# A change to a kernel

A Trainium2 kernel in raw Bass. Each change is traced through the code before it is run; then its result is given, and at the end why.

## The inputs

From the reference program:

~~~python
D_MODEL = 1024
BATCH = 1
SEQ = 512
DEPTH = 2
GRID_W = 64
CTX_LEN = 256
D_FF = 4 * D_MODEL
N_MOD = 6
MLA_HEADS = 8
QK_NOPE = 64
QK_ROPE = 32
QK_DIM = QK_NOPE + QK_ROPE
V_DIM = 64
MLA_WIDTH = MLA_HEADS * V_DIM
Q_LORA = 256
KV_LORA = 128
AXIS_DIM = QK_ROPE // 2
ROPE_THETA = 10000.0
Q_BLOCK = 128
SM_SCALE = 1.0 / math.sqrt(QK_DIM)
CONF_WIDTH = 256
CONF_K = 31
SC_WIDTH = 256
SC_K = 3
MIX_WIDTH = MLA_WIDTH + CONF_WIDTH + SC_WIDTH
Q_END = Q_LORA
KV_START = Q_END
KV_END = KV_START + KV_LORA
ROPE_END = KV_END + QK_ROPE
CONF_END = ROPE_END + 2 * CONF_WIDTH
IN_WIDTH = CONF_END + 3 * SC_WIDTH
EPS = 1e-6
DN_HEADS = 4
DN_DK = 128
DN_DV = 128
DN_CONV = 4
DN_CHUNK = 64
DN_WIDTH = DN_HEADS * DN_DV
POOL_WINDOWS = (2, 4, 8, 16)
POOL_GROUP = 128
POOL_WIDTH = POOL_GROUP * len(POOL_WINDOWS)
SA_HEADS = 4
SA_HEAD_DIM = 128
SA_WIDTH = SA_HEADS * SA_HEAD_DIM
IDX_HEADS = 4
IDX_DIM = 64
TOPK_MAX = 256
NORM_EPS = 1e-6
N_BRANCH = 3
BRANCH_WIDTH = 512
def setup_inputs(seed=0):
    out = dict(first_inputs(seed))
    for name, value in second_inputs(seed + 1).items():
        if name != "x":
            out[name + "_2"] = value
    return out
def setup_inputs(seed=0):
    import zlib
    import numpy as np
    out = dict(_drawn_inputs(seed))
    spreads = {}
    factors = {'g_q': 7.514,
     'conf_dw_b': 5.848,
     'conf_ln_g': 3.876,
     'conf_ln_b': 8.0,
     'norm_g_2': 3.262,
     'gate_b_2': 8.0,
     'dn_onorm_2': 8.0,
     'q_norm_2': 8.0,
     'k_norm_2': 8.0}
    for name, (base, spread) in spreads.items():
        noise = np.random.default_rng([zlib.crc32(name.encode()), seed]).standard_normal(out[name].shape)
        drawn = base * np.exp(spread * noise) if base else spread * noise
        out[name] = jnp.asarray(drawn.astype(out[name].dtype))
    for name, factor in factors.items():
        out[name] = (out[name] * factor).astype(out[name].dtype)
    return out
~~~

## The kernel

This version passes the check below. Parts that the changes do not touch are left out, as marked.

~~~python
import math
from contextlib import ExitStack
import numpy as np
import concourse.bass as bass
from concourse import mybir
L = 2
NH, QD = 8, 96
BIG = 1.0e30
SMALL = -3.0e38
MARK = -3.3e38
SM1 = 1.0 / math.sqrt(96.0)
SM2 = 128.0 ** -0.5
# ... lines 13 to 88 left out
def constants():
# ... lines 90 to 116 left out
    both = np.concatenate([ar, ac], 1)
# ... lines 118 to 127 left out
    def matmul(self, o, l, r, **k):
        COUNT[0] += 2 if l.dtype == mybir.dt.float32 else 1
        return self.e.matmul(o, l, r, **k)
# ... lines 131 to 137 left out
class Engine:
    def __init__(self, eng, sem, chain, task):
        self.eng, self.sem, self.chain, self.seen, self.task = eng, sem, chain, {}, task
    def wait(self, *toks):
        for t in toks:
            if t is None:
                continue
            if isinstance(t, list):
                self.wait(*t)
                continue
            sem, value = t
            if self.seen.get(sem.name, 0) < value:
                self.seen[sem.name] = value
                self.eng.wait_ge(sem.h, value)
    def __call__(self, make, *waits):
        self.wait(*waits)
        if self.chain:
            self.wait(self.last())
# ... lines 156 to 159 left out
    def quiet(self, make, *waits):
        self.wait(*waits)
        make(self.eng)
    def dma(self, make, sem, *waits):
        self.wait(*waits)
# ... lines 165 to 167 left out
    def last(self):
        return (self.sem, self.sem.n) if self.sem.n else None
# ... lines 170 to 202 left out
def program(nc, a_wbig, a_wmod, a_x, a_ctx, a_cv, a_cols1, a_cols2, a_rows2, a_const, a_out, stop=None):
    f32, f32r = mybir.dt.float32, mybir.dt.float32r
    ALU, ACT, AX = mybir.AluOpType, mybir.ActivationFunctionType, mybir.AxisListType
# ... lines 206 to 211 left out
    with ctx:
# ... lines 213 to 218 left out
        def sb(shape, dt=f32, stack=None):
# ... lines 220 to 222 left out
            for e_ in (V, A, G, S):
                e_.wait(*toks)
# ... lines 225 to 227 left out
        V, A, G, P, S = (Engine(e, sem(n), n in ("s_v", "s_a", "s_g"), task) for e, n in ((nc.vector, "s_v"), (nc.scalar, "s_a"), (nc.gpsimd, "s_g"),
                                                        (nc.tensor, "s_p"), (nc.sync, "s_s")))
        P.eng = Px(P.eng)
        X = sb([128, 4, 1024])
# ... lines 232 to 263 left out
        def pair():
            sm = task[0].small
            n = next(n for n in sm if n % 2 == 0 and n + 1 in sm and not busy[n] and not busy[n + 1])
            sm.remove(n)
            sm.remove(n + 1)
            sm += [n, n + 1]
# ... lines 270 to 275 left out
        def bank():
            sm = task[0].small
            n = next(n for n in sm if not busy[n])
            sm.remove(n)
            sm.append(n)
            busy[n] = True
            return BK[n], n, list(bfree[n])
        def free_bank(n, *toks):
            busy[n] = False
            bfree[n] = list(toks)
# ... lines 286 to 293 stand in the diff
                due += ratio
                while left and due >= 1.0:
                    due -= 1.0
                    task[0] = side
                    left = next(other, "end") != "end"
                task[0] = main
            task[0] = side
            side.small, side.spare = list(range(4, 8)), None
            if left:
                run(other)
            task[0] = main
            main.small = [4, 5, 6, 7]
            for k_, v_ in side.lasts.items():
                main.lasts[k_] = max(main.lasts.get(k_, v_), v_, key=lambda t: t[1])
# ... lines 308 to 313 left out
        def load_rest():
            for dst, src in ((XC[:, :, :], a_ctx), (cols2[:, :, :], a_cols2), (rows2[:, :, :], a_rows2),
                             (X[:, :, :], a_x)):
# ... lines 317 to 337 left out
        def release_raw(u, *toks):
            raw_free[u % NR] = list(toks)
            released.add(u)
# ... lines 341 to 345 left out
        def split(u):
# ... lines 347 to 353 left out
            t2 = G(lambda e: e.tensor_tensor(lo, raw, hi.bitcast(f32), ALU.subtract), parts[u], t1, w_free[s])
# ... lines 355 to 362 left out
        fill = {"work": iter(()), "rate": 0.0, "due": 0.0}
        def tick():
            fill["due"] += fill["rate"]
            while fill["due"] >= 1.0:
                fill["due"] -= 1.0
                next(fill["work"], None)
        def start_fill(work, rate):
            fill.update(work=work, rate=rate, due=0.0)
            next(work)
        def gap(n):
            if task[0] is main:
                for _ in range(n):
                    next(fill["work"], None)
        def end_fill():
            run(fill["work"])
            fill["rate"] = 0.0
        later = []
        def defer(f):
            later.append(f)
# ... lines 382 to 384 left out
        def gemm(key, mode, act, T, tiles, w, evac, ready):
# ... lines 386 to 389 left out
            for kh in range(tiles // 2):
# ... lines 391 to 397 left out
                for k in range(2):
                    kk = 2 * kh + k
                    P.wait(t1, t2, ready[kk] if isinstance(ready, dict) else ready)
                    for b in range(nb):
                        if kk == 0:
                            P.wait(gfree[task[0].gb[b]])
                        for n, (wp, ap) in enumerate(((hi3, aH), (hi3, aL), (lo3, aH))):
                            if mode == "TM":
                                lhs, rhs = ap[:, kk, 128 * b:128 * b + 128], wp[:, k, :]
                                out = GB[b][:, 0:w]
                            else:
                                lhs, rhs = wp[:, k, 128 * b:128 * b + 128], ap[:, kk, 0:T]
                                out = GB[b][:, 0:T]
                            first, final = kk == 0 and n == 0, kk == tiles - 1 and n == 2
                            def mm(e, out=out, lhs=lhs, rhs=rhs, first=first, final=final):
                                return e.matmul(out, lhs, rhs, start=first, stop=final)
# ... lines 414 to 427 left out
        def rstd(out, ss, n, inv, eps, *waits):
            t = V(lambda e: e.tensor_scalar(out, ss, inv, eps, ALU.mult, ALU.add), *waits)
            return G(lambda e: e.tensor_tensor(out, out, half[:, 0:n], ALU.pow), t)
        def sumsq(src, junk, out, *waits):
            return A(lambda e: e.activation(junk, src, ACT.Square, accum_out=out), *waits)
        t0 = G(lambda e: e.memset(half[:, :], -0.5))
        for e_ in (V, A, G, P):
            e_.wait(loaded)
        P.wait(t0)
# ... lines 437 to 440 left out
        def fence():
            toks = list(task[0].lasts.values())
            for e_ in (V, A, G, P):
                e_.wait(*toks)
        s_mod = [sem(f"s_mod{n}") for n in range(16)]
        modtok = {}
        def modulation(i, slots, lo, hi):
            sc = scope()
            ring = [sb([128, 8, 128], stack=sc) for _ in range(slots)]
            rows = [sb([2, 128], stack=sc) for _ in range(2)]
            free, used = [None] * slots, [None, None]
            got = {}
            bm = c1("b_mod", i)
            def load(j):
                if j < hi:
                    n = j % slots
                    src = a_wmod[(48 * i + j) * 131072:(48 * i + j + 1) * 131072].rearrange("(p n) -> p n", p=128)
                    dst = ring[n][:, :, :].rearrange("p k n -> p (k n)")
                    got[j] = S.dma(lambda e: e.dma_start(dst, src), s_mod[n], free[n])
            def turn(j, a):
                rw = rows[j % 2]
                B, bn, w0 = bank()
                P.wait(a, w0)
                used[j % 2] = P(lambda e: e.transpose(B[:, 0:2], rw[:, :], ident[0:2, 0:2]))
                t = A(lambda e: e.activation(MODS[i][:, j, :], B[:, 0:2], ACT.Identity, bias=bm[:, j:j + 1]),
                      used[j % 2])
                free_bank(bn, t)
                derived(i, j, t)
            for j in range(lo, lo + slots):
                load(j)
            yield
            for j in range(lo, hi):
                W, rw = ring[j % slots], rows[j % 2]
                B, bn, w0 = bank()
                P.wait(got[j], scv_ready, w0)
                for k in range(8):
                    def mm(e, k=k):
                        return e.matmul(B[0:2, 0:128], SCV[:, k, :], W[:, k, :], start=(k == 0), stop=(k == 7))
                    tok = P(mm) if k == 7 else P.quiet(mm)
                a = A(lambda e: e.activation(rw[:, :], B[0:2, 0:128], ACT.Copy), tok, used[j % 2])
                free_bank(bn, a)
                free[j % slots] = tok
                if j > lo:
                    turn(j - 1, last)
                    load(j - 1 + slots)
                last = a
                yield
            turn(hi - 1, last)
            sc.close()
# ... lines 490 to 500 left out
        def first_modulation():
# ... lines 502 to 505 left out
            got, free = {}, [None] * 16
# ... lines 507 to 514 left out
            for g in range(6):
                B, bn, w0 = bank()
                P.wait(scv_ready, w0)
                for j in range(4 * g, 4 * g + 4):
                    P.wait(got[j])
# ... lines 520 to 529 left out
                P.wait(a, w0)
# ... lines 531 to 540 left out
        def store_split(src, k, dst, tmp_free, *waits):
            h, l = dst
            t1 = V(lambda e: e.tensor_copy(h, src), *waits)
            t2 = G(lambda e: e.tensor_tensor(l, src, h.bitcast(f32), ALU.subtract), t1, *waits)
            return [t1, t2]
        def prep(x, nt, scale, shift, stk, afree):
            T = 128 * nt
            A.wait(afree)
# ... lines 549 to 557 left out
            tm = [sb([128, T], stack=stk) for _ in range(2)]
            xfree, tfree = [None, None], [[], []]
            ready = {}
            for k in range(8):
# ... lines 562 to 566 left out
                P.wait(a, w0)
# ... lines 568 to 577 left out
                else:
                    e1 = A(lambda e: e.activation(f[:, :], B[:, 0:T], ACT.Identity, bias=shift(k),
                                                  scale=scale(k)), tok, tfree[k % 2])
# ... lines 581 to 585 left out
        def row_of(col, stk, *waits):
            row = sb([128, 1024], stack=stk)
            Q, qn, w0 = pair()
            P.wait(w0, *waits)
            P.wait(modtok[0], modtok.get(1))
            for j in range(8):
                tok = P(lambda e: e.matmul(Q[:, 128 * j:128 * j + 128],
                                           col[:, j:j + 1].to_broadcast([128, 128]), ident, start=True, stop=True))
# ... lines 594 to 596 left out
        def residual(x, y, nt, row, trow, stk, ready):
# ... lines 598 to 603 left out
            tr = rstd(r, task[0].st[:, 0:nt], nt, 1.0 / 1024, 1e-6, tk)
            for t in range(nt):
                a = V(lambda e: e.scalar_tensor_tensor(y[:, t, :], y[:, t, :], r[:, t:t + 1], row[:, :],
                                                       ALU.mult, ALU.mult), tr, trow)
                V(lambda e: e.tensor_tensor(x[:, t, :], x[:, t, :], y[:, t, :], ALU.add), a)
        def rotate(dst, p1, p2, co, si, tmp, waits):
            d1, d2 = dst
            ta, tb, tc, td = tmp
            a = V(lambda e: e.tensor_tensor(ta, p1, co, ALU.mult), *waits)
            b = V(lambda e: e.tensor_tensor(tb, p2, si, ALU.mult))
            c = G(lambda e: e.tensor_tensor(tc, p2, co, ALU.mult), *waits)
            d = G(lambda e: e.tensor_tensor(td, p1, si, ALU.mult))
            u = V(lambda e: e.tensor_tensor(d1, ta, tb, ALU.subtract), a, b, c, d)
            return [u, V(lambda e: e.tensor_tensor(d2, tc, td, ALU.add), c, d)]
        def transposes(out, srcs, waits):
            P.wait(*waits)
            for j, (o, s_) in enumerate(zip(out, srcs)):
                f = (lambda e, o=o, s_=s_: e.transpose(o, s_, ident))
                if j < len(srcs) - 1:
                    P.quiet(f)
                else:
                    return P(f)
        def attention1(qtm, ktm, Vb, nk, nt, Z8, stk, finish, aside):
# ... lines 627 to 630 left out
            sm = task[0].st
# ... lines 632 to 636 left out
            def load_head(h, last):
# ... lines 638 to 642 left out
                got, at = [eq], eq
                for k0 in range(0, nk, 4):
# ... lines 645 to 651 left out
                    got.append(at)
                if h < 2:
                    for k0 in range(0, nk, 4):
# ... lines 655 to 659 left out
                        got.append(at)
                free_pair(qn, [at, eq])
                kq[h] = got
            def logits(u):
                h, t = divmod(u, nt)
                b, n, m = h % 2, u % 3, u % 2
                Q, qn, w0 = pair()
                P.wait(w0, kq[h])
                for j in range(2):
                    c0, cn = j * nh, min(nh, nk * 128 - j * nh)
                    tok = P(lambda e: e.matmul(Q[:, 512 * j:512 * j + cn], QT[b][:, 128 * t:128 * t + 128],
                                               KT[b][:, c0:c0 + cn], start=True, stop=True))
                free_h[b] = [tok]
# ... lines 673 to 679 stand in the diff
            def turned(u, job):
                Q, qn, te, rs, ri = job
                n, m = u % 3, u % 2
                tn = V(lambda e: e.reciprocal(ri, rs), te)
                tok = transposes([Q[:, 128 * j:128 * j + 128] for j in range(nk)],
                                 [PP[m][:, 128 * j:128 * j + 128] for j in range(nk)], [te])
                free_p[m] = tok
# ... lines 687 to 691 left out
            def valued(u, job):
# ... lines 693 to 695 left out
                P.wait(ev)
# ... lines 697 to 705 left out
            P.wait(A.last(), V.last(), G.last())
# ... lines 707 to 723 left out
        def mix1(i, s, x, nt, Z8, qtm, ktm, Vb, zT, zsc, last_ctx):
            T = 128 * nt
# ... lines 726 to 735 left out
            yield from gemm("zt", "TM", (AH, AL), T, 8, 416, ev_z, ready)
# ... lines 737 to 740 left out
            for t in range(nt):
                sumsq(z[:, t, 0:256], J[:, :], task[0].st[:, t:t + 1], A.last())
                tk = sumsq(z[:, t, 256:384], J[:, 0:128], task[0].st[:, 4 + t:5 + t], A.last())
# ... lines 744 to 746 left out
            a = rstd(rr[:, 0:nt], task[0].st[:, 0:nt], nt, 1.0 / 256, 1e-6, tk, V.last())
            b = rstd(rr[:, 4:4 + nt], task[0].st[:, 4:4 + nt], nt, 1.0 / 128, 1e-6, tk, V.last())
# ... lines 749 to 754 left out
            for j in range(3):
# ... lines 756 to 761 left out
                zr.append(A(lambda e: e.activation(zT[:, j, 0:T], B[:, 0:T], ACT.Copy, scale=sc), tok))
                free_bank(bn, zr[-1])
            kr = z[:, 0:nt, 384:416]
            if rope:
                kv = kr.rearrange("p t (h a c) -> p t h a c", h=2, a=2)
                tmp = [sb([128, nt, 2, 8], stack=sub) for _ in range(4)]
# ... lines 768 to 773 left out
            if not last_ctx:
# ... lines 775 to 780 left out
                rt = [sb([128, 8, 2, 8], stack=sub2) for _ in range(4)]
                U = sb([128, 2, T + 30], stack=sub2)
                H2 = sb([128, 2, T + 2], stack=sub2)
                for c in range(2):
                    G(lambda e: e.memset(U[:, c, 0:15], 0.0))
                    tz = G(lambda e: e.memset(U[:, c, T + 15:T + 30], 0.0))
# ... lines 787 to 807 left out
                for c in range(2):
                    G(lambda e: e.memset(H2[:, c, 0:1], 0.0))
                    tz = G(lambda e: e.memset(H2[:, c, T + 1:T + 2], 0.0))
# ... lines 811 to 833 left out
            if not last_ctx:
                us = [use("wq"), use("wq")]
                Wq = [RAW[u % NR][:, 0:768].rearrange("p (k n) -> p k n", k=2) for u in us]
                for t in range(nt):
                    Q, qn, w0 = pair()
                    P.wait(parts[us[0]], parts[us[1]], w0, zr)
# ... lines 840 to 857 left out
            for t in range(nt):
                Q, qn, w0 = pair()
                P.wait(parts[u], w0, zr)
# ... lines 861 to 879 left out
            def put(src, c0, t, *waits):
                B, bn, w0 = bank()
                tok = transposes([B[:, 128 * c:128 * c + 128] for c in range(4)],
                                 [src[:, 128 * c:128 * c + 128] for c in range(4)], [w0, *waits])
# ... lines 884 to 926 left out
            def finish(t, o):
                src = at[:, t, :]
                B, bn, w0 = bank()
                ss, rr_ = cst[:, t, 13:14], cst[:, t, 14:15]
# ... lines 931 to 957 left out
        def mlp(i, s, x, nt):
            T = 128 * nt
# ... lines 960 to 967 left out
            for g in range(4):
# ... lines 969 to 979 left out
                for hf in range(2):
                    def ev(b, B, tok, hf=hf, g=g):
# ... lines 982 to 984 left out
                        else:
                            ytok[(b, hf)] = V(lambda e: e.tensor_tensor(y, B[:, :], y, ALU.add), tok, ytok[(b, hf)])
# ... lines 987 to 989 left out
                    bfree = yield from gemm("w2", "TM", (BH, BL), T, 8, 512, ev, done)
# ... lines 991 to 993 left out
        def ln_rows():
            for i in range(L):
                B, bn, w0 = bank()
                P.wait(w0)
                for j, name in enumerate(("conf_ln_g", "conf_ln_b")):
                    for c in range(2):
                        col = c1(name, i)[:, c:c + 1].to_broadcast([128, 128])
# ... lines 1001 to 1004 left out
        def block1():
# ... lines 1006 to 1009 left out
            for e_ in (V, A, G):
                e_.wait((s_in, s_in.n))
            ln_rows()
            for i in range(L):
# ... lines 1014 to 1021 left out
                if i == 0:
# ... lines 1023 to 1026 left out
                    start_fill(modulation(0, 4, 24, 48), 0.2)
# ... lines 1028 to 1035 left out
                        own = scope()
                Z8 = sb([128, 2048], stack=own)
                qtm = sb([128, 4, 768], stack=own)
                zsc = scope()
                zT = sb([128, 3, 512], stack=zsc)
                ready = yield from mix1(i, 0, X, 4, Z8, qtm, ktm, Vb, zT, zsc, False)
                own.close()
                stk.close()
# ... lines 1044 to 1057 stand in the diff
                if stop == f"mlp{i}":
                    return
        def silu_psum(dst, B, tok, *waits):
            a = A(lambda e: e.activation(dst, B, ACT.Tanh, scale=0.5), tok, *waits)
            b = G(lambda e: e.tensor_scalar(dst, dst, 0.5, 0.5, ALU.mult, ALU.add), a)
            return V(lambda e: e.tensor_tensor(dst, B, dst, ALU.mult), b)
        hgb = []
        def gates(i, n, hf, GT, gt, ready, gfree_):
            bt = hgb[i][:, :]
            def ev_g(b, B, tok):
                c = A(lambda e: e.activation(GT[:, b, :], B, ACT.Tanh, scale=0.5,
                                             bias=bt[:, 8 * n + 4 * hf + b:8 * n + 4 * hf + b + 1]), tok,
                      gfree_.get(b))
                gt[b] = G(lambda e: e.tensor_scalar(GT[:, b, :], GT[:, b, :], 0.5, 0.5, ALU.mult, ALU.add), c)
                return [c]
            yield from gemm("gate", "FM", (AH, AL), 512, 8, 512, ev_g, ready)
        def branch(first, hf, GT, gt, M, Y, yready, mt):
            gf = {}
            def ev_b(b, B, tok):
# ... lines 1077 to 1081 left out
                gf[b] = mt[4 * hf + b] = V(lambda e: e.tensor_tensor(m, m, GT[:, b, :], ALU.add), a, mt[4 * hf + b])
# ... lines 1083 to 1085 left out
        def delta_in(i, F, ready):
            sub = scope()
            U = sb([128, 4, 515], stack=sub)
            tz = None
            for c in range(4):
                tz = G(lambda e: e.memset(U[:, c, 0:3], 0.0))
            cw = c2("conv_w_2", i).rearrange("p (c k) -> p c k", c=12)
            ufree = [None] * 4
# ... lines 1094 to 1112 stand in the diff
            flush()
# ... lines 1114 to 1120 stand in the diff
            gc = sb([128, 4, 4], stack=stk)
            ea = sb([128, 4], stack=stk)
            a = A(lambda e: e.activation(be[:, :, :], SM[:, :, 0:4], ACT.Tanh, scale=0.5))
            tbe = V(lambda e: e.tensor_scalar(be[:, :, :], be[:, :, :], 0.5, 0.5, ALU.mult, ALU.add), a)
            t = V(lambda e: e.tensor_tensor(gg[:, :, :], SM[:, :, 4:8],
                                            r2("dt_bias_2", i).unsqueeze(1).to_broadcast([128, 4, 4]), ALU.add))
            t = V(lambda e: e.tensor_scalar(gt[:, :, :], gg[:, :, :], -1.0, None, ALU.mult), t)
# ... lines 1128 to 1131 left out
            t = V(lambda e: e.scalar_tensor_tensor(gg[:, :, :], gg[:, :, :], 0.0, gt[:, :, :], ALU.max, ALU.add), c)
            t = V(lambda e: e.tensor_tensor(gg[:, :, :], gg[:, :, :],
                                            ea[:, :].unsqueeze(1).to_broadcast([128, 4, 4]), ALU.mult), t)
# ... lines 1135 to 1140 left out
            def h4(ap):
                return ap.rearrange("p (h n) -> p h n", h=4)
            def bc(col):
                return col.unsqueeze(2).to_broadcast([128, 4, 128])
            def mask(ap):
                return ap.unsqueeze(1).to_broadcast([128, 4, 128])
            def mm4(o, lhs, rhs, *waits):
                P.wait(*waits)
                for h in range(4):
                    def mm(e, h=h):
                        return e.matmul(o[:, 128 * h:128 * h + 128], lhs[:, h, :], rhs[:, h, :], start=True, stop=True)
                    tok = P(mm) if h == 3 else P.quiet(mm)
                return tok
            def turn4(o, src, *waits):
                return transposes([o[:, 128 * h:128 * h + 128] for h in range(4)], [src[:, h, :] for h in range(4)],
                                  list(waits))
            def rstd_g(out, ss, inv, *waits):
                t = G(lambda e: e.tensor_scalar(out, ss, inv, 1e-6, ALU.mult, ALU.add), *waits)
                return G(lambda e: e.tensor_tensor(out, out, half[:, 0:4], ALU.pow), t)
            St = h4(sb([128, 512], stack=stk)[:, :])
            state = [V(lambda e: e.memset(St, 0.0))]
            lev = con("lev").rearrange("p (s n) -> p s n", s=7)
            turn_of = [0]
            def chunk(n, D, s_):
                cs = slice(128 * n, 128 * n + 128)
                qT, kT, vb = (F[j][:, :, cs] for j in range(3))
                kn, T, Lm, LT, AT, TT, X = (D[j] for j in range(7))
# ... lines 1168 to 1171 left out
                C, b2, w0 = bank()
                tq = turn4(C, qT, w0)
                yield
                a = A(lambda e: e.activation(X, h4(B), ACT.Square), tk, prev)
                a = V(lambda e: e.tensor_reduce(s_[:, 0:4], X, AX.X, ALU.add), a)
                r = rstd_g(s_[:, 4:8], s_[:, 0:4], 1.0, a)
                c = A(lambda e: e.activation(AT, h4(C), ACT.Square), tq)
                c = V(lambda e: e.tensor_reduce(s_[:, 8:12], AT, AX.X, ALU.add), c)
                r2_ = rstd_g(s_[:, 12:16], s_[:, 8:12], 1.0, c)
                r2_ = G(lambda e: e.tensor_scalar(s_[:, 12:16], s_[:, 12:16], SM2, None, ALU.mult), r2_)
                tkn = V(lambda e: e.tensor_tensor(kn, h4(B), bc(s_[:, 4:8]), ALU.mult), r)
                free_bank(b1, tkn)
                tqn = V(lambda e: e.tensor_tensor(AT, h4(C), bc(s_[:, 12:16]), ALU.mult), r2_)
                free_bank(b2, tqn)
                B, b1, w0 = bank()
                P.wait(w0)
                for h in range(4):
                    tk = P(lambda e, h=h: e.matmul(B[:, 128 * h:128 * h + 128],
                                                   gg[:, n, h:h + 1].to_broadcast([128, 128]), con("ut"),
                                                   start=True, stop=True))
                C, b2, w0 = bank()
                tv = turn4(C, vb, w0)
                yield
                tgr = A(lambda e: e.activation(GR, h4(B), ACT.Copy), tk)
                free_bank(b1, tgr)
                tvb = V(lambda e: e.tensor_tensor(vb, h4(C), bc(be[:, n, :]), ALU.mult), tv, tbe)
# ... lines 1198 to 1201 left out
                a = G(lambda e: e.tensor_tensor(s_[:, 20:24], gl, gc[:, n, :], ALU.subtract), tgr, tgc)
# ... lines 1203 to 1206 left out
                C, b2, w0 = bank()
                tq = turn4(C, AT, w0, tqn)
                yield
                tkT = A(lambda e: e.activation(kT, h4(B), ACT.Copy), tk)
                free_bank(b1, tkT)
                tqT = A(lambda e: e.activation(qT, h4(C), ACT.Copy), tq)
                free_bank(b2, tqT)
                a = V(lambda e: e.tensor_tensor(X, mask(con("ml")), GR, ALU.subtract), tgr, tkn)
                a = V(lambda e: e.tensor_tensor(X, X, bc(gc[:, n, :]), ALU.add), a)
                a = A(lambda e: e.activation(X, X, ACT.Exp), a)
                a = V(lambda e: e.tensor_tensor(X, X, bc(be[:, n, :]), ALU.mult), a)
                B, b1, w0 = bank()
                tk = mm4(B, kT, kT, w0, tkT)
                C, b2, w0 = bank()
                tq = mm4(C, kT, qT, w0, tqT)
                yield
                tL = V(lambda e: e.tensor_tensor(Lm, h4(B), X, ALU.mult), tk, a)
                free_bank(b1, tL)
                a = V(lambda e: e.tensor_tensor(X, mask(con("mu")), GR, ALU.add), tL)
                a = V(lambda e: e.tensor_tensor(X, X, bc(gc[:, n, :]), ALU.subtract), a)
                a = A(lambda e: e.activation(X, X, ACT.Exp), a)
# ... lines 1228 to 1230 left out
                tAT = V(lambda e: e.tensor_tensor(AT, h4(C), X, ALU.mult), tq, a)
                free_bank(b2, tAT)
                tLT = A(lambda e: e.activation(LT, h4(B), ACT.Copy), tk)
                free_bank(b1, tLT)
                a = A(lambda e: e.activation(X, GR, ACT.Exp), tAT)
                tqg = V(lambda e: e.tensor_tensor(qT, qT, X, ALU.mult), a, tqT)
                t = V(lambda e: e.tensor_tensor(X, Lm, mask(lev[:, 0, :]), ALU.mult), tqg)
                tT = V(lambda e: e.tensor_tensor(T, mask(ident), X, ALU.subtract), t)
                tke = G(lambda e: e.tensor_tensor(Lm, kn, bc(s_[:, 16:20]), ALU.mult), tbg, tkn, tLT, t)
                B, b1, w0 = bank()
                tk = turn4(B, T, w0, tT)
                yield
                tTT = A(lambda e: e.activation(TT, h4(B), ACT.Copy), tk)
# ... lines 1244 to 1266 stand in the diff
                C, b2, w0 = bank()
                tq = mm4(C, Lm, TT, w0, tke)
                yield
                tu = A(lambda e: e.activation(T, h4(B), ACT.Copy), tk)
                free_bank(b1, tu)
                tw = A(lambda e: e.activation(X, h4(C), ACT.Copy), tq)
                free_bank(b2, tw)
# ... lines 1274 to 1276 left out
                tk = mm4(B, X, St, w0, tw, state[0])
                yield
                tv = V(lambda e: e.tensor_tensor(T, T, h4(B), ALU.subtract), tk, tu)
                free_bank(b1, tv)
                B, b1, w0 = bank()
                P.wait(w0, tqg, tv, tAT)
# ... lines 1283 to 1286 left out
                C, b2, w0 = bank()
                tk = mm4(C, LT, T, w0, tkd)
                yield
                a = V(lambda e: e.tensor_tensor(St, St, bc(s_[:, 24:28]), ALU.mult), to, tgl)
                state[0] = V(lambda e: e.tensor_tensor(St, St, h4(C), ALU.add), a, tk)
                free_bank(b2, state[0])
                turn_of[0] = n + 1
                a = A(lambda e: e.activation(X, h4(B), ACT.Square), to)
                a = V(lambda e: e.tensor_reduce(s_[:, 28:32], X, AX.X, ALU.add), a)
                r = rstd_g(s_[:, 32:36], s_[:, 28:32], 1.0 / 128, a)
                a = V(lambda e: e.tensor_tensor(X, h4(B), bc(s_[:, 32:36]), ALU.mult), r)
                free_bank(b1, a)
                B, b1, w0 = bank()
                tk = turn4(B, X, w0, a)
                yield
                assert len(za) >= 4
                a = V(lambda e: e.scalar_tensor_tensor(SZ[:, :, cs], h4(B), c2("dn_onorm_2", i)[:, 0:1],
                                                       SZ[:, :, cs], ALU.mult, ALU.mult), tk, za[0:4])
                free_bank(b1, a)
                za.append(a)
            def lane(ns):
                D = [h4(sb([128, 512], stack=stk)[:, :]) for _ in range(7)]
# ... lines 1309 to 1316 left out
        def pooling(i, SZ, ready):
# ... lines 1318 to 1321 left out
            for u_ in U2:
                tz = G(lambda e: e.memset(u_[:, 0:16], 0.0))
            pooled = {}
            pcs = con("pc").rearrange("p (g n) -> p g n", g=4)
            def ev(b, B, tok):
                U = U2[0]
                a = A(lambda e: e.activation(U[:, 16:528], B[:, :], ACT.Copy), tok, pooled.get(b - 1))
                src, w, t = U[:, :], 1, [a, tz]
                bufs = [W1, W2]
                for m in range(b + 1):
                    dst = bufs[m % 2]
                    t = V(lambda e, dst=dst, src=src, w=w: e.tensor_tensor(dst[:, 2 * w - 1:528], src[:, 2 * w - 1:528],
                                                                           src[:, w - 1:528 - w], ALU.add), t)
                    src, w = dst[:, :], 2 * w
                o = YT[:, b, :]
                t = V(lambda e, src=src, w=w: e.scalar_tensor_tensor(o[:, 16:512], src[:, 32:528], 1.0 / w,
                                                                     U[:, 32:528], ALU.mult, ALU.subtract), t)
                t1 = V(lambda e, src=src: e.tensor_tensor(o[:, 0:16], src[:, 16:32], pcs[:, b, :], ALU.mult), t)
                pooled[b] = V(lambda e: e.tensor_tensor(o[:, 0:16], o[:, 0:16], U[:, 16:32], ALU.subtract), t1)
# ... lines 1341 to 1343 left out
            def ev_z(b, B, tok):
                zt[b] = silu_psum(SZ[:, b, :], B[:, :], tok)
# ... lines 1346 to 1350 left out
            for b in range(4):
                B, bn, w0 = bank()
                tok = P(lambda e: e.matmul(B, W[:, b, :], YT[:, b, :], start=True, stop=True), parts[u], w0, pooled[b])
                t = V(lambda e: e.scalar_tensor_tensor(SZ[:, b, :], B, ps[:, b:b + 1], SZ[:, b, :],
# ... lines 1355 to 1357 left out
            release_raw(u, tok)
            stk.close()
            return zt
        def sparse_in(i, SM, SZ, KT, QT, VV, IQ, IK, wi, ready, ya):
            sub = scope()
            TMs = [sb([128, 4, 512], stack=sub) for _ in range(2)]
            rt = [sb([128, 5, 64], stack=sub) for _ in range(4)]
# ... lines 1365 to 1391 stand in the diff
                    B, bn, w0 = bank()
                    tk = transposes([B[:, 128 * t:128 * t + 128] for t in range(4)],
                                    [TM[:, t, 128 * h:128 * h + 128] for t in range(4)],
                                    [w0, [rots[key][b] for b in range(4)]])
                    a = A(lambda e: e.activation(dst[:, h, :], B, ACT.Copy), tk)
                    free_bank(bn, a)
            yield from heads("kc", TMs[0], "k_norm_2")
# ... lines 1399 to 1402 left out
            yield from gemm("vc", "TM", (AH, AL), 512, 8, 512, ev_v, ready)
# ... lines 1404 to 1406 left out
            for t in range(4):
                v = SM[:, t, 8:328].rearrange("p (h n) -> p h n", h=5)
                tmp = [x_[:, :, 0:32] for x_ in rt]
                ir = rotate((v[:, :, 0:32], v[:, :, 32:64]), v[:, :, 0:32], v[:, :, 32:64],
                            ric[:, t, :].unsqueeze(1).to_broadcast([128, 5, 32]),
                            ris[:, t, :].unsqueeze(1).to_broadcast([128, 5, 32]), tmp, [V.last(), G.last()])
            V(lambda e: e.tensor_scalar(wi, SM[:, :, 328:332], 1.0 / 16, None, ALU.mult))
            def ev_z(b, B, tok):
                return [silu_psum(SZ[:, b, :], B, tok, ya)]
            yield from gemm("zc", "FM", (AH, AL), 512, 8, 512, ev_z, ready)
            for h in range(5):
                B, bn, w0 = bank()
                tk = transposes([B[0:64, 128 * t:128 * t + 128] for t in range(4)],
                                [SM[:, t, 8 + 64 * h:72 + 64 * h] for t in range(4)], [w0, ir])
# ... lines 1421 to 1424 left out
        def sparse(i, SZ, KT, QT, VV, IQ, IK, wi, out):
            stk = scope()
            fence()
            sm = task[0].st
# ... lines 1429 to 1433 left out
            m8 = sm[:, 40:48]
            rlf, tbs = [None, None], {}
            def select(t):
# ... lines 1437 to 1441 left out
                for h in range(4):
# ... lines 1443 to 1450 left out
                    else:
                        acc = V(lambda e: e.scalar_tensor_tensor(sc[:, 0:nk], q[:, 0:nk], w_, sc[:, 0:nk],
                                                                 ALU.mult, ALU.add), a, acc)
# ... lines 1454 to 1464 left out
            def attend(t):
                nk, bias = 128 * (t + 1), biases[t % 2]
                cs = slice(128 * t, 128 * t + 128)
                for hp in range(2):
# ... lines 1469 to 1474 left out
                    mx, nm, rs, ri = (sm[:, 16 + 2 * j:18 + 2 * j] for j in range(4))
# ... lines 1476 to 1481 left out
                    for j in range(2):
                        te = A(lambda e: e.activation(PP[:, j, 0:nk], PP[:, j, 0:nk], ACT.Exp, bias=nm[:, j:j + 1],
                                                      scale=SM2, accum_out=rs[:, j:j + 1]), a)
# ... lines 1485 to 1495 left out
                    P.wait(w0, e_)
# ... lines 1497 to 1502 left out
                    a = V(lambda e: e.tensor_tensor(O[:, 256 * hp:256 * hp + 256].rearrange("p (h n) -> p h n", h=2),
                                                    B[:, 0:256].rearrange("p (h n) -> p h n", h=2),
                                                    ri.unsqueeze(2).to_broadcast([128, 2, 128]), ALU.mult),
# ... lines 1506 to 1511 left out
                ty = V(lambda e: e.tensor_tensor(SZ[:, :, cs], B.rearrange("p (h n) -> p h n", h=4), SZ[:, :, cs],
# ... lines 1513 to 1526 left out
        def to_branch(SZ, Y, waits):
            return {c: store_split(SZ[:, c, :], c, (Y[0][:, c, :], Y[1][:, c, :]), None, waits) for c in range(4)}
        def block2():
            first.close()
            for i in range(L):
                hgb.append(sb([128, 24]))
                t = V(lambda e: e.tensor_scalar(hgb[i][:, :], c2("gate_b_2", i), 0.5, None, ALU.mult))
                A.wait(t)
            for i in range(L):
# ... lines 1536 to 1538 left out
                SM = sb([128, 4, 332], stack=smc)
                SZ = sb([128, 4, 512], stack=base)
                wi = sb([128, 4, 4], stack=base)
                sub = scope()
                ready = prep(X, 4, lambda k: c2("norm_g_2", i)[:, k:k + 1], None, sub, [])
                def ev_s(b, B, tok):
                    return [A(lambda e: e.activation(SM[:, b, :], B[:, 0:332], ACT.Copy), tok)]
                yield from gemm("sm", "TM", (AH, AL), 512, 8, 332, ev_s, ready)
                sub.close()
                fsc = scope()
                F = [sb([128, 4, 512], stack=fsc) for _ in range(3)]
                yield from delta_in(i, F, ready)
                za, mt = [], {}
                def pool_part():
                    def ev_za(b, B, tok):
                        za.append(silu_psum(SZ[:, b, :], B, tok))
                        return [za[-1]]
                    yield from gemm("za", "FM", (AH, AL), 512, 8, 512, ev_za, ready)
                    sub, zsc = scope(), scope()
                    SZ1 = sb([128, 4, 512], stack=zsc)
                    pt = yield from pooling(i, SZ1, ready)
                    Y = [sb([128, 4, 512], f32r, sub) for _ in range(2)]
                    yr = to_branch(SZ1, Y, list(pt.values()))
                    zsc.close()
                    GT = sb([128, 4, 512], stack=sub)
                    gf = {}
                    for hf in range(2):
                        gt = {}
# ... lines 1567 to 1573 stand in the diff
                yra = to_branch(SZ, YA, za[-1:])
                asc = scope()
                KT, QT, VV = (sb([128, 4, 512], stack=asc) for _ in range(3))
                IQ, IK = sb([64, 4, 512], stack=asc), sb([64, 512], stack=asc)
                yield from sparse_in(i, SM, SZ, KT, QT, VV, IQ, IK, wi[:, :, :], ready, list(yra.values()))
                smc.close()
                yc = []
                g2 = {}
# ... lines 1582 to 1595 left out
                both(gate_part(), sparse(i, SZ, KT, QT, VV, IQ, IK, wi[:, :, :], yc), R2_)
                asc.close()
                Y = [sb([128, 4, 512], f32r, gsc) for _ in range(2)]
                yr = to_branch(SZ, Y, yc)
                for hf in range(2):
                    yield from branch(False, hf, g2[hf][0], g2[hf][1], M, Y, yr, mt)
                mr = {k: store_split(M[:, k, :], k, (AH[:, k, :], AL[:, k, :]), None, mt[k], P.last())
                      for k in range(8)}
                gsc.close()
                for hf in range(2):
                    def ev(b, B, tok):
                        xs = X[:, b, 512 * hf:512 * hf + 512]
                        return [V(lambda e: e.tensor_tensor(xs, xs, B, ALU.add), tok)]
                    yield from gemm("wout", "TM", (AH, AL), 512, 8, 512, ev, mr)
# ... lines 1610 to 1616 stand in the diff
            load_rest()
            for e_ in (V, A, G):
                e_.wait((s_in, s_in.n))
            while state["used"] < next(j for j, u in enumerate(units) if u[0] == "sm"):
                u = state["used"]
                state["used"] += 1
                release_raw(u, parts[u])
        if stop is None or stop[0] in "bl":
            run(block2())
        fence()
        s_out = sem("s_out")
        S.wait(V.last(), A.last(), G.last(), P.last())
        t = S.dma(lambda e: e.dma_start(a_out.rearrange("b (t p) d -> p (b t) d", p=128), X[:, :, :]), s_out)
        S.wait(t)
        for p in s_raw:
            if p.n:
                S.wait((p, p.n))
# ... lines 1634 to 1675 left out
~~~

## The check

Each version is built for the chip and then run in the instruction-level simulator with its race detector on. The run must end, and the outputs must be finite and agree with the reference within bounds. A version can fail by a data race, a semaphore race, a deadlock, NaN or inf, wrong values, a read of memory that it has not written, or a refusal by the build. The simulator fills memory that was never written with NaN and refuses most reads of bytes that still belong to an earlier tile. The race detector takes semaphore waits and drains, with what follows from them, as order. Queue order serves between TensorE's matmuls and transposes, except in the row-tile case below; on another engine it does not order a compute instruction's write after an earlier compute instruction's read, whatever the distance. It also counts as data races, when nothing orders them, two engines on one PSUM bank and 32-partition quadrant, reads included; two matmuls from different row tiles of one tiling mode into one bank and quadrant; and two Pool instructions in which different Q7 cores both read or both write the same 16 partitions, the cores being counted from each operand's start partition. A wait on an engine's compute instruction covers its earlier compute instructions. Most reads of SBUF or PSUM bytes last written under another tensor's name are refused, padding included.

## Change 1, to the kernel above

~~~diff
--- before.py
+++ after.py
@@ -286,8 +286,8 @@
         def run(gen):
             for _ in gen:
                 pass
-        def both(gen, other, ratio=1.0):
-            due, left = 0.0, True
+        def both(gen, other, ratio=1.0, late=0):
+            due, left = -ratio * late, True
             main.small = list(main.gb)
             side.lasts = dict(main.lasts)
             for _ in gen:
@@ -673,7 +673,7 @@
                 lg = Q.rearrange("p (a n) -> p a n", a=2)[:, :, 0:nh]
                 mx, nm, rs, ri = (sm[:, 32 + 4 * n + j:33 + 4 * n + j] for j in range(4))
                 a = V(lambda e: e.tensor_reduce(mx, lg, AX.XY, ALU.max), tok, free_s[n])
-                a = G(lambda e: e.tensor_scalar(nm, mx, -SM1, None, ALU.mult), a)
+                a = V(lambda e: e.tensor_scalar(nm, mx, -SM1, None, ALU.mult), a)
                 te = A(lambda e: e.activation(PP[m][:, :].rearrange("p (a n) -> p a n", a=2), lg, ACT.Exp,
                                               bias=nm, scale=SM1, accum_out=rs), a, free_p[m])
                 return Q, qn, te, rs, ri
@@ -1044,14 +1044,15 @@
                 stk = scope()
                 y = sb([128, 4, 1024], stack=stk)
                 row, trow = row_of(GPS[i][:, 0, :, 0], stk)
+                if i == 0:
+                    start_fill(modulation(1, 6, 0, 48), 0.0)
                 yt = yield from project("wo", 4, y, ready)
                 residual(X, y, 4, row, trow, stk, yt)
                 stk.close()
                 if stop == f"mix{i}":
                     return
                 if i == 0:
-                    end_fill()
-                    start_fill(modulation(1, 6, 0, 48), MR)
+                    fill["rate"] = MR
                     yield from mlp(i, 1, XC, 2)
                 yield from mlp(i, 0, X, 4)
                 end_fill()
@@ -1094,19 +1095,23 @@
             tmp, tfree = [sb([128, 512], stack=sub) for _ in range(2)], [None, None]
             for n, key in enumerate(("qa", "ka", "va")):
                 def ev(b, B, tok, n=n):
-                    f = F[n][:, b, :]
                     a = A(lambda e: e.activation(U[:, b, 3:515], B[:, :], ACT.Copy), tok, ufree[b])
-                    defer(lambda: rest(n, b, f, a))
+                    defer(lambda: conv(n, b, a))
+                    if b:
+                        defer(lambda: silu(n, b - 1))
+                    if b == 3:
+                        defer(lambda: silu(n, b))
                     return [a]
-                def rest(n, b, f, a):
-                    w = cw[:, 4 * n + b, :]
+                def conv(n, b, a):
+                    f, w = F[n][:, b, :], cw[:, 4 * n + b, :]
                     t = V(lambda e: e.tensor_scalar(f, U[:, b, 0:512], w[:, 0:1], None, ALU.mult), a, tz)
                     for k in range(1, 4):
                         t = V(lambda e, k=k: e.scalar_tensor_tensor(f, U[:, b, k:k + 512], w[:, k:k + 1], f,
                                                                     ALU.mult, ALU.add), t)
                     ufree[b] = t
-                    q = tmp[b % 2][:, :]
-                    c = A(lambda e: e.activation(q, f, ACT.Tanh, scale=0.5), t, tfree[b % 2])
+                def silu(n, b):
+                    f, q = F[n][:, b, :], tmp[b % 2][:, :]
+                    c = A(lambda e: e.activation(q, f, ACT.Tanh, scale=0.5), ufree[b], tfree[b % 2])
                     t = G(lambda e: e.tensor_scalar(q, q, 0.5, 0.5, ALU.mult, ALU.add), c)
                     tfree[b % 2] = V(lambda e: e.tensor_tensor(f, f, q, ALU.mult), t)
                 yield from gemm(key, "FM", (AH, AL), 512, 8, 512, ev, ready)
@@ -1114,7 +1119,6 @@
             sub.close()
         def delta(i, F, SM, SZ, za):
             stk = scope()
-            fence()
             be = sb([128, 4, 4], stack=stk)
             gg = sb([128, 4, 4], stack=stk)
             gt = sb([128, 4, 4], stack=stk)
@@ -1244,23 +1248,43 @@
                 free_bank(b1, tTT)
                 tx = None
                 for s in range(1, 7):
+                    w = 1 << s
+                    def part(ap, h, odd):
+                        return ap[:, h, :].rearrange("p (g t b) -> p g t b", t=2, b=w)[:, :, odd, :]
+                    def parts4(ap, odd):
+                        return ap.rearrange("p h (g t b) -> p h g t b", t=2, b=w)[:, :, :, odd, :]
+                    def dense(o, h=None):
+                        if h is None:
+                            return o[:, 0:256].rearrange("p (h g b) -> p h g b", h=4, b=w)
+                        return o[:, 64 * h:64 * h + 64].rearrange("p (g b) -> p g b", b=w)
+                    def mmh(o, lhs, rhs, odd, *waits):
+                        P.wait(*waits)
+                        for h in range(4):
+                            def mm(e, h=h):
+                                return e.matmul(dense(o, h), lhs[:, h, :], part(rhs, h, odd), start=True, stop=True)
+                            tok = P(mm) if h == 3 else P.quiet(mm)
+                        return tok
+                    tz = G(lambda e: e.memset(parts4(X, 1), 0.0), tx, tT)
                     B, b1, w0 = bank()
-                    tk = mm4(B, LT, T, w0, tLT, tT)
+                    tk = mmh(B, LT, T, 0, w0, tLT, tT)
                     yield
-                    tX = V(lambda e: e.tensor_tensor(X, h4(B), mask(lev[:, s, :]), ALU.mult), tk, tx)
+                    msk = lev[:, s, :].rearrange("p (g t b) -> p g t b", t=2, b=w)[:, :, 0, :]
+                    tX = V(lambda e: e.tensor_tensor(parts4(X, 0), dense(B),
+                                                     msk.unsqueeze(1).to_broadcast([128, 4, 64 // w, w]), ALU.mult),
+                           tk, tx, tz)
                     free_bank(b1, tX)
                     if s == 6:
                         tkd = G(lambda e: e.tensor_tensor(LT, kn, bc(s_[:, 20:24]), ALU.mult), tdg, tkn, tk)
                     B, b1, w0 = bank()
-                    tx = tk = mm4(B, X, TT, w0, tX, tTT)
+                    tx = tk = mmh(B, X, TT, 1, w0, tX, tTT)
                     if s < 6:
                         C, b2, w0 = bank()
-                        tx = mm4(C, TT, X, w0)
+                        tx = mmh(C, TT, X, 0, w0)
                     yield
-                    tTT = V(lambda e: e.tensor_tensor(TT, TT, h4(B), ALU.subtract), tk, tx)
+                    tTT = V(lambda e: e.tensor_tensor(parts4(TT, 1), parts4(TT, 1), dense(B), ALU.subtract), tk, tx)
                     free_bank(b1, tTT)
                     if s < 6:
-                        tT = V(lambda e: e.tensor_tensor(T, T, h4(C), ALU.subtract), tx)
+                        tT = V(lambda e: e.tensor_tensor(parts4(T, 0), parts4(T, 0), dense(C), ALU.subtract), tx)
                         free_bank(b2, tT)
                 B, b1, w0 = bank()
                 tk = mm4(B, TT, vb, w0, tTT, tvb)
@@ -1365,27 +1389,42 @@
             sq = sb([128, 512], stack=sub)
             sm = task[0].st
             rac, ras = (con(n_).rearrange("p (t n) -> p t n", t=4) for n_ in ("rac", "ras"))
-            rots = {}
+            rots, sqf, rtf = {}, [None] * 5, [None]
             def heads(key, TM, gname):
                 g = r2(gname, i).unsqueeze(1).to_broadcast([128, 4, 128])
                 rot = rots[key] = {}
+                got = {}
                 def ev(b, B, tok):
                     a = A(lambda e: e.activation(TM[:, b, :], B, ACT.Copy), tok)
-                    defer(lambda: rest(b, a))
+                    defer(lambda: squares(b, a))
+                    if b:
+                        defer(lambda: scaled(b - 1))
+                        defer(lambda: rotated(b - 1))
+                    if b == 3:
+                        defer(lambda: scaled(b))
+                        defer(lambda: rotated(b))
                     return [a]
-                def rest(b, a):
-                    a = A(lambda e: e.activation(sq[:, :], TM[:, b, :], ACT.Square), a, V.last())
-                    a = V(lambda e: e.tensor_reduce(sm[:, 0:4], sq[:, :].rearrange("p (h n) -> p h n", h=4), AX.X,
-                                                    ALU.add), a)
-                    r = rstd(sm[:, 8:12], sm[:, 0:4], 4, 1.0 / 128, 1e-6, a)
+                def squares(b, a):
+                    ss, rr_ = sm[:, 4 * b:4 * b + 4], sm[:, 16 + 4 * b:20 + 4 * b]
+                    a = A(lambda e: e.activation(sq[:, :], TM[:, b, :], ACT.Square), a, sqf[0])
+                    a = V(lambda e: e.tensor_reduce(ss, sq[:, :].rearrange("p (h n) -> p h n", h=4), AX.X, ALU.add),
+                          a)
+                    sqf[0] = a
+                    got[b] = rstd(rr_, ss, 4, 1.0 / 128, 1e-6, a, sqf[1 + b])
+                def scaled(b):
                     tm = TM[:, b, :].rearrange("p (h n) -> p h n", h=4)
-                    f = V(lambda e: e.tensor_tensor(tm, tm,
-                                                    sm[:, 8:12].unsqueeze(2).to_broadcast([128, 4, 128]), ALU.mult), r)
-                    a = V(lambda e: e.tensor_tensor(tm, tm, g, ALU.mult), f)
+                    rr_ = sm[:, 16 + 4 * b:20 + 4 * b]
+                    a = V(lambda e: e.tensor_tensor(tm, tm, rr_.unsqueeze(2).to_broadcast([128, 4, 128]), ALU.mult),
+                          got[b])
+                    sqf[1 + b] = a
+                    got[b] = V(lambda e: e.tensor_tensor(tm, tm, g, ALU.mult), a)
+                def rotated(b):
+                    tm = TM[:, b, :].rearrange("p (h n) -> p h n", h=4)
                     co = rac[:, b, :].unsqueeze(1).to_broadcast([128, 4, 64])
                     si = ras[:, b, :].unsqueeze(1).to_broadcast([128, 4, 64])
                     rot[b] = rotate((tm[:, :, 0:64], tm[:, :, 64:128]), tm[:, :, 0:64], tm[:, :, 64:128], co, si,
-                                    [x_[:, 0:4, :] for x_ in rt], [a, V.last(), G.last()])
+                                    [x_[:, 0:4, :] for x_ in rt], [got[b], rtf[0]])
+                    rtf[0] = rot[b]
                 yield from gemm(key, "TM", (AH, AL), 512, 8, 512, ev, ready)
             def turn_heads(key, TM, dst):
                 for h in range(4):
@@ -1567,7 +1606,7 @@
                         yield from gates(i, 1, hf, GT, gt, ready, gf)
                         gf = yield from branch(True, hf, GT, gt, M, Y, yr, mt)
                     sub.close()
-                both(pool_part(), delta(i, F, SM, SZ, za), R1)
+                both(pool_part(), delta(i, F, SM, SZ, za), R1, LATE)
                 fsc.close()
                 ysc = scope()
                 YA = [sb([128, 4, 512], f32r, ysc) for _ in range(2)]
@@ -1610,7 +1649,7 @@
                 base.close()
                 if stop == f"l{i}":
                     return
-        R1, R2_, MR = 1.0, 0.6, 0.1
+        R1, R2_, MR, LATE = 0.7, 0.6, 0.1, 12
         if stop != "b2only":
             run(block1())
         else:
~~~

### Trace

1. Hunks in order.
- `both`: new `late`; `due` starts at `-ratio * late`.
- `logits`: `nm` (column 33+4n of `sm`) is written by V instead of G.
- `block1`: `start_fill(modulation(1, 6, 0, 48), 0.0)` moves ahead of `project("wo", ...)`. `end_fill()` goes, and the rate becomes MR before `mlp`. Touches a 6 x 4 KiB ring, two rows and `s_mod[0..5]`.
- `delta_in`: `rest` splits into `conv` and `silu`, with `silu` one block behind. Touches U, F, tmp, `ufree`, `tfree`.
- `delta`: `fence()` removed.
- `chunk`, levels 1 to 6: matmuls on half the columns, 256 PSUM columns in use. X, T, TT are updated by halves, plus one memset of X on G.
- `heads`: `rest` splits into `squares`, `scaled`, `rotated`; statistics move to `sm[0:16]` and `sm[16:32]`.
- R1 becomes 0.7, and LATE is 12.

2. `both`. With ratio 0.7 and late 12, `due` starts at -8.4. After 13 yields of main it is 0.7, after 14 it is 1.4, so `delta` starts at yield 14. If main ended early, `if left: run(other)` would still run it. `R1` and `LATE` are bound before `run(block2())`. The other call has `late=0`, so `due` is 0 as before.

3. `nm` on V. Does V overwrite a bias that ScalarE still reads from unit u-3? The reduce into `mx` waits `free_s[n]`, and `nm` follows it with `a`. The old G write had no wait beyond that same `a`, so the same ordering reaches the new writer. ScalarE waits on the new `a`. The operands are SBUF [128,1] columns with an immediate, legal on V. Closed.

4. The earlier `modulation(1, ...)`. `start_fill` performs one `next`, which runs `scope()`, the allocations and loads 0 to 5, up to the first `yield`. No bank is taken. With rate 0.0, `tick` adds nothing during `wo`. The loads have `free[n]` None, and S waits only on tokens already issued, so no cycle forms. The ring outlives `stk` (`y`, `row`). Scopes that close out of allocation order already occur in `pool_part` interleaved with `delta`, so this order of closing is not new in kind. At this point `own` with Z8 and qtm is closed.

5. Is `modulation(0, 4, 24, 48)` finished when its generator is replaced? It needs 25 further `next` calls after its first one: 24 turns of the loop, then `turn(hi - 1, last)`. The removed `end_fill()` would have run any that were still left. Calls come at least from `tick` at rate 0.2 and from `gap(n)`, through the context's `project` and `residual` and then the other stream's `mix1`. The calls to `tick` and `gap`, and lines 1028 to 1035, are left out, so the count cannot be formed. An unfinished generator would leave columns of MODS[0] unwritten for `mlp`. The question stays open as a risk. The printed lines do not show a failure: `gap` calls `next` whatever the rate.

6. `delta_in`. The deferred order is conv0; conv1, silu0; conv2, silu1; conv3, silu2, silu3. `silu(n, b-1)` reads `ufree[b-1]` after `conv(n, b-1)` set it and before `conv(n+1, b-1)`, since the queue keeps the order of `later`. `n` is a default of `ev` and is passed on, so late binding does no harm. `q` waits `tfree[b % 2]`: block 2 waits for the V multiply of block 0. F is written by V, read by A after `ufree[b]`, and written by V after G, which followed A. Closed.

7. Does the longer queue lag? There are 8 items per gemm here instead of 4, and 1+3+3+5 = 12 in `heads`. If `conv(n, b)` were not issued before the next gemm's `ev`, U would be overwritten with an old `ufree[b]`. The lines of `gemm` that drain `later` are left out. The explicit `flush()` stands before `sub.close()`, so nothing is issued after the tiles are freed. The pace inside `gemm` cannot be judged and remains a small risk.

8. Removed `fence()`. It made V, A, G and P wait on `task[0].lasts`. P is the one that matters: `turn4(C, qT, w0)` reads F, last written by V in `silu`, with only a bank token. Does P hold a V token later than those writes? The preamble computes `gg` on V after all silu work in V's chained order. The chunk's matmul on `gg[:, n, h:h+1]` has only `P.wait(w0)`, and the old fence stood before `gg` was written. So in the passing kernel some wait in the left-out lines brings P past `gg`'s V token, and that token covers the earlier silu writes. It lies in 1128 to 1140 or 1168 to 1171. The prefix sum `gc` in the preamble is the likely place, though its line is not visible. Closed as far as printed lines go.

9. `side.lasts` is copied when `both` starts, while `delta` now opens its scope 14 main yields later. Could it take memory that main freed meanwhile? Main's first section is the `za` gemm, which closes no scope. `pooling` closes `stk` only after two more gemms. With 8 or 16 yields per gemm, yield 14 falls before that close. With 4 per gemm it would fall after. The yield lines of `gemm` are left out, so a small risk stays.

10. Algebra of the level loop. Lm is lower triangular (`ml`), and T = I - lev0∘Lm. At level s, w = 2^s, T is block diagonal with blocks of w, and the mask keeps odd-block rows by even-block columns. L·T is therefore needed only in even column blocks: `part(T, h, 0)`. X^T·TT is nonzero only in odd column blocks, matching `part(rhs, h, 1)` and `parts4(TT, 1)`. T·X lies in even column blocks, matching `parts4(T, 0)`. The values agree with the old full update.

11. Shapes. At s=1 there are 32 groups of 2, at s=3 8 groups of 8, at s=6 1 group of 64; each is 64 columns per head. `dense` covers 4 x 64 = 256 fp32 inside one bank, and every column read was written by `mmh`. The tensor_tensor operands have partition plus three dimensions, the form of the [128, nt, 2, 8] rotary tiles. One PSUM input per VectorE instruction is kept, as the Trainium skill's PSUM page requires. The memset on G is in SBUF, legal.

12. Hazards on X. X as stationary is read in full. Its odd half comes from `tz`, its even half from `tX`, and `tX` waits `tz`. P waits `tX`, so both halves are written first. The memset at s=1 waits `tT`, V's last read of X. At s=2 it waits the previous `tx`, the final matmul reading X. At s=6 `tx` is the TT product; A's later write of X waits `tq`, a younger P instruction. TT and T updates wait `tx`, after all P reads. LT's overwrite at s=6 waits `tk`. All closed.

13. `heads`. `sq` is written by A after `sqf[0]`, V's reduce. Slots: b=0 uses 0:4 and 16:20, b=3 uses 12:16 and 28:32; the main task's `sm` reaches at least 44 by `ri` in `attention1`. `rr_` is rewritten after `sqf[1+b]`, and V waited on G's pow before reading it. In `rotated`, G's tc and td wait `rtf[0]`, which includes V's read of both; V's write of d1 waits c and d. `sqf` has five entries, index 4 at most. None tokens are skipped by `wait`. Closed.

14. Weighing. No printed line leads to a failure. The riskiest new access is the reading of X's zeroed half by P, closed by `tk, tx, tz` on `tX`. Next is P's first read of F without the fence, covered by the V token for `gg`. What remains is unseen: whether the replaced modulation had finished, the pace of the deferred queue, and the yields per gemm. The forecast is that the version passes.

Verdict before the run: it passes the check (chance of passing: 71 in 100).

### Result

The version passed the check.

## Why change 1 passed

A near version read memory that it had not written, or went out of bounds:

~~~text
RuntimeError: Attempt to read data for sbuf tensor t213_20480 (id: 218) accessed memory that's potentially conflicting with
  - t193_16872 (line 225, 
~~~

From that version to this one:

~~~diff
--- before.py
+++ after.py
@@ -1097,11 +1097,11 @@
                 def ev(b, B, tok, n=n):
                     a = A(lambda e: e.activation(U[:, b, 3:515], B[:, :], ACT.Copy), tok, ufree[b])
-                    defer(lambda: conv(b, a))
+                    defer(lambda: conv(n, b, a))
                     if b:
-                        defer(lambda: silu(b - 1))
+                        defer(lambda: silu(n, b - 1))
                     if b == 3:
-                        defer(lambda: silu(b))
+                        defer(lambda: silu(n, b))
                     return [a]
-                def conv(b, a, n=n):
+                def conv(n, b, a):
                     f, w = F[n][:, b, :], cw[:, 4 * n + b, :]
                     t = V(lambda e: e.tensor_scalar(f, U[:, b, 0:512], w[:, 0:1], None, ALU.mult), a, tz)
@@ -1110,5 +1110,5 @@
                                                                     ALU.mult, ALU.add), t)
                     ufree[b] = t
-                def silu(b, n=n):
+                def silu(n, b):
                     f, q = F[n][:, b, :], tmp[b % 2][:, :]
                     c = A(lambda e: e.activation(q, f, ACT.Tanh, scale=0.5), ufree[b], tfree[b % 2])
~~~

The easiest place to break was the deferred work of `delta_in`. `conv` and `silu` are defined inside `for n, key in enumerate(("qa", "ka", "va"))`, so each pass rebinds both names. The lambdas put in `later` look those names up only when they run, and `flush()` comes after the whole loop, so some can run once the next key's functions stand.

This version is safe because `def ev(b, B, tok, n=n)` fixes the key. `defer(lambda: conv(n, b, a))` and `defer(lambda: silu(n, b - 1))` pass it on, and both bodies take it as an argument. Whichever definition is found, `F[n]` and `cw[:, 4 * n + b, :]` are the right ones.

The near version had `def conv(b, a, n=n)` and `def silu(b, n=n)`, called without `n`. A leftover item of `qa` then used the default of `ka`: a `conv` left `F[0]` without that block, or a `silu` read `F[1]` before any write. Likely the refused tensor is such an F tile over an older tile's bytes; the message names no instruction, and which read came first is not shown.

The late-binding rule is Python's, seen in the code. The refusal of bytes held by another tile comes from the check and the message.

On a chip. No chip run of this version is shown, and a pass in the simulator leaves that open.

The trace in hindsight. Step 6 decided it: "`n` is a default of `ev` and is passed on, so late binding does no harm" is exactly what the near version lacked. Recounted: `due` is 0.7 after 13 yields and 1.4 after 14; 25 further `next` calls finish the replaced `modulation`; the deferred items are 8 per key in `delta_in` and 12 in `heads`; each head has 64 columns at every level.

Steps 5, 7, 8 and 9 rested on left-out lines. The pass settles for the simulator that the replaced generator left nothing needed undone, that the queue kept pace, that TensorE's reads of F stayed ordered without `fence()`, and that the late start broke no tile. It does not show which wait protects F.

To carry over. When work is deferred past the end of a loop pass, check every name its lambda looks up, including functions redefined in the loop: a default argument on the redefined function does not hold the old value, while an argument passed from a frame that already fixed it does.
